# A change to a kernel

A Trainium2 kernel in raw Bass. Each change is traced through the code before it is run; then its result is given, and at the end why.

## The inputs

From the reference program:

~~~python
D_MODEL = 1024
BATCH = 1
SEQ = 256
DEPTH = 2
GRID_W = 64
CTX_LEN = 256
N_EVEN = (DEPTH + 1) // 2
N_ODD = DEPTH // 2
N_MOD = 6
A_HEAD_DIM = 64
A_WIDTH = D_MODEL // 2
A_HEADS = A_WIDTH // A_HEAD_DIM
DECAY_RANK = 64
ICLR_RANK = 64
GATE_RANK = 128
DECAY_SCALE = math.exp(-0.5)
GN_EPS = 64e-5
A_PROJ = 3 * A_WIDTH + 2 * DECAY_RANK + 2 * ICLR_RANK + GATE_RANK
A_SPLITS = (A_WIDTH, 2 * A_WIDTH, 3 * A_WIDTH,
            3 * A_WIDTH + DECAY_RANK, 3 * A_WIDTH + 2 * DECAY_RANK,
            3 * A_WIDTH + 2 * DECAY_RANK + ICLR_RANK, 3 * A_WIDTH + 2 * DECAY_RANK + 2 * ICLR_RANK)
B_WIDTH = D_MODEL // 2
B_BLOCK_DIM = 64
B_BLOCKS = B_WIDTH // B_BLOCK_DIM
CONV_W = 4
LRU_C = 8.0
EVEN_PROJ = A_PROJ + 2 * B_WIDTH
EVEN_MIX = A_WIDTH + B_WIDTH
C_QK_DIM = 64
C_V_DIM = 2 * C_QK_DIM
C_HEADS = D_MODEL // C_V_DIM
C_WIDTH = C_HEADS * C_V_DIM
Q_BLOCK = 128
ROPE_BASE = 10000.0
N_KEYS = 128
N_EXPERTS = N_KEYS * N_KEYS
PEER_HEADS = 8
PEER_QDIM = 256
~~~

The reference program's inputs, by name, type and shape:

~~~text
x: float32 [1, 256, 1024]
c: float32 [1, 1024]
ctx: float32 [1, 256, 1024]
c_ctx: float32 [1024]
w_mod: float32 [2, 1024, 6144]
b_mod: float32 [2, 6144]
even_w_in: float32 [1, 1024, 2944]
even_mu: float32 [1, 1920]
even_w_out: float32 [1, 1024, 1024]
rwkv_w0: float32 [1, 2, 512]
rwkv_w_up: float32 [1, 2, 64, 512]
rwkv_a0: float32 [1, 2, 512]
rwkv_a_up: float32 [1, 2, 64, 512]
rwkv_g_up: float32 [1, 128, 512]
rwkv_k_k: float32 [1, 512]
rwkv_k_a: float32 [1, 512]
rwkv_r_k: float32 [1, 8, 64]
rwkv_ln_w: float32 [1, 512]
rwkv_ln_b: float32 [1, 512]
lru_conv_w: float32 [1, 4, 512]
lru_conv_b: float32 [1, 512]
lru_wa: float32 [1, 2, 8, 64, 64]
lru_ba: float32 [1, 2, 512]
lru_wx: float32 [1, 2, 8, 64, 64]
lru_bx: float32 [1, 2, 512]
lru_lam: float32 [1, 2, 512]
attn_w_qkv: float32 [1, 1024, 3072]
attn_q_g: float32 [1, 64]
attn_k_g: float32 [1, 64]
attn_lam_q1: float32 [1, 64]
attn_lam_k1: float32 [1, 64]
attn_lam_q2: float32 [1, 64]
attn_lam_k2: float32 [1, 64]
attn_sub_g: float32 [1, 128]
attn_w_o: float32 [1, 1024, 1024]
peer_w_q: float32 [2, 1024, 2048]
peer_keys: float32 [2, 2, 128, 128]
peer_u: float32 [2, 16384, 1024]
peer_v: float32 [2, 16384, 1024]
~~~

## The kernel

This version passes the check below. Parts that the changes do not touch are left out, as marked.

~~~python
import math
from contextlib import ExitStack
import numpy as np
import concourse.bass as bass
from concourse import mybir
F32 = mybir.dt.float32
U32 = mybir.dt.uint32
ALU = mybir.AluOpType
ACT = mybir.ActivationFunctionType
AX = mybir.AxisListType.X
P = 128
D = 1024
KD = D // P
TILES = 4
TOK = TILES * P
SEG = TOK // 2
HEADS = 8
HD = 64
AW = HEADS * HD
# ... lines 20 to 23 left out
MOD_CHUNKS = 6 * D // 512
FIRST_CHUNKS = 2 * D // 512
GROUPS = 4
# ... lines 27 to 37 left out
TOPK = 16
NKEYS = 128
LAM_INIT = 0.8 - 0.6 * math.exp(-0.3)
# ... lines 41 to 43 left out
    def __init__(self, eng, sem):
        self.eng, self.sem, self.n = eng, sem, 0
# ... lines 46 to 51 left out
    def __init__(self, nc, psum=True):
        self.nc, self.stack, self.handles = nc, ExitStack(), []
        Phase.made += 1
        if psum:
            self.ps = self.stack.enter_context(nc.psum_tensor(f"psum_{Phase.made}", [P, 8, 512], F32))
    def sb(self, name, shape, dt=F32):
        return self.stack.enter_context(self.nc.sbuf_tensor(f"{name}_{Phase.made}", shape, dt))
    def sems(self, *names):
        new = [self.nc.alloc_semaphore(f"{n}_{Phase.made}") for n in names]
        self.handles += new
        return new
# ... lines 63 to 101 left out
def modulation(nc, a, ident, X, scol, sel, z, zT, wring, spare, modcol, load_next):
    HALVES, RING = 2 * FIRST_CHUNKS, MOD_RING
# ... lines 104 to 110 left out
        scolz = spare[:, 2, 0:32 * KD].rearrange("p (k c) -> p k c", k=KD)
        ss = ph.sb("ss", [P, TILES])
        ps = ph.ps
        c_in, sel_in, b_in, scol_zero, scol_done, tanh_done, half_done, silu_done, part_mm, acc_done, sums_mm, row_done, col_mm, col_done = ph.sems(
            "c_in", "sel_in", "b_in", "scol_zero", "scol_done", "tanh_done", "half_done", "silu_done", "part_mm", "acc_done", "sums_mm", "row_done", "col_mm", "col_done")
# ... lines 116 to 239 left out
def shift_scale_act(nc, modcol, layer, zT, source, ks, segs, done=None):
# ... lines 241 to 249 left out
def groups(nc, bank, scol, weight, ks):
    for i, k in enumerate(ks):
        g = 32 * (k % GROUPS)
        m = nc.tensor.matmul(bank[g:g + 32], scol[:, k], weight[:, i], start=(k < GROUPS), stop=(k >= KD - GROUPS))
    return m
LRU_CHUNKS = [(0, c) for c in range(FIRST_CHUNKS, MOD_CHUNKS)]
LATE_CHUNKS = MOD_CHUNKS - FIRST_CHUNKS
def keep_busy(nc, bank, ident, rhs, count):
    for _ in range(count):
        nc.tensor.matmul(bank, ident, rhs, start=True, stop=True)
# ... lines 260 to 262 left out
def plus_one(n):
    return 1.0 if n // 2 in (SCALE1, SCALE2) else 0.0
def row_of(mod, layer, seg, part):
    return mod[layer, seg, part * D:(part + 1) * D].partition_broadcast(P)
def project_and_recur(nc, a, ident, zT, paR, rkv, kk, low, xb, gateF, wmod, wmod_in, wring, w_in, gw, gcol, gate_in,
                      yT, mod, scol, sel, rows, row_out):
    RING, PADS, BANKS, SEGW, SLOTS, HALF_RING = IN_RING, 3, 3, SEG + 4, len(row_out), 2
    CONVS, FIRST_A, UNITS = 4, IN_CHUNKS - A_CHUNKS, 8
# ... lines 271 to 275 left out
    with Phase(nc) as ph:
# ... lines 277 to 287 left out
        scolz = ph.sb("scolz", [P, KD, 32])
# ... lines 289 to 293 left out
        ps = ph.ps
        turn_mm, turned, ss_done, std_done = ph.sems("turn_mm", "turned", "ss_done", "std_done")
        c_in, mm_done, evac_done, pad_used, own, zero_done = ph.sems(
            "c_in", "mm_done", "evac_done", "pad_used", "prj_dve", "zero_done")
        scol_zero, scol_ready, part_mm, acc_done, sums_mm, row_done = ph.sems(
            "scol_zero", "scol_ready", "part_mm", "acc_done", "sums_mm", "row_done")
# ... lines 300 to 303 left out
        with nc.Block() as block:
# ... lines 305 to 387 left out
            def _(act):
                act.wait_ge(zero_done, 1)
                def evacuate(i):
# ... lines 391 to 397 left out
                    bank = ps[:, i % BANKS].rearrange("p (s t) -> p s t", s=2)
# ... lines 399 to 538 left out
def rwkv_scan(nc, a, ident, low, rkv, kk, O, KT, rows_out):
    UNITS = [(0, 0), (1, 1), (0, 1), (1, 0), (0, 2), (1, 3), (0, 3), (1, 2)]
    NU = len(UNITS)
# ... lines 542 to 544 left out
    with Phase(nc) as ph:
# ... lines 546 to 571 left out
        X = ph.sb("X", [P, HEADS, HD])
# ... lines 573 to 579 left out
        ps = ph.ps
# ... lines 581 to 605 left out
        with nc.Block() as block:
# ... lines 607 to 615 left out
            def _(pe):
# ... lines 617 to 623 left out
                def sums(n):
# ... lines 625 to 646 left out
                def scores(n, side, banks, ready, pair):
                    for h in (2 * pair, 2 * pair + 1):
                        i = 2 * (h // 4) + h % 2
                        m = nc.tensor.matmul(ps[:, banks[i], place(h):place(h) + 256], side[half(h), n % 2, pair], qrF[half(h), n % 2, pair],
                                             start=True, stop=True)
                        if pair % 2:
                            m.then_inc(ready, 1)
# ... lines 654 to 778 left out
            def _(act):
# ... lines 780 to 789 left out
                def sums(n):
# ... lines 791 to 811 left out
                for d in range(2):
                    rows = slice(HD * d, HD * d + HD)
# ... lines 814 to 895 left out
            def _(dve):
# ... lines 897 to 931 left out
                for n, (d, t) in enumerate(UNITS):
# ... lines 933 to 948 left out
                    def turn_off_blocks(g):
                        dve.wait_ge(y_done, 2 * (LEVELS * n + LEVELS - 2) + g + 1)
                        for lo in (0, HD):
                            at = lambda x: slice(lo + x.start, lo + x.stop)
# ... lines 953 to 1013 left out
def rwkv_finish(nc, a, ident, low, rkv, O, KT, yT, modcol, scol, sel):
    with Phase(nc) as ph:
        rows = ph.sb("rows", [P, 2, AW])
# ... lines 1017 to 1026 left out
        scolz = ph.sb("scolz", [P, KD, 32])
# ... lines 1028 to 1030 left out
        scol_zero, scol_ready, o_read, part_mm, acc_done, rsum_mm, rsum_done, row_done, b_in, col_mm, col_done, row_own = ph.sems(
            "scol_zero", "scol_ready", "o_read", "part_mm", "acc_done", "rsum_mm", "rsum_done", "row_done", "b_in", "col_mm", "col_done", "row_own")
        ps = ph.ps
        shift_in, sq_done, sum_done, gt_done = ph.sems("shift_in", "sq_done", "sum_done", "gt_done")
        c_in, th_done, sg_done, o_mm, g_mm, var_done, std_done, rk_done, bonus_done, tr_mm, ev_done, own, pool_own = ph.sems(
# ... lines 1036 to 1149 left out
def out_and_experts(nc, a, layer, ident, tiles, weight, yT, X, mod, home, ahead=None, after=None):
    RING, DIAGS, AHEAD = 8, 4, 2
    NT = len(tiles)
# ... lines 1153 to 1159 left out
    NU = len(tiles) * HEADS
    SEGS = sorted({t // 2 for t in tiles})
    seg_of = lambda i: SEGS.index(tiles[i] // 2)
    col = lambda i: slice(P * (tiles[i] % NT), P * (tiles[i] % NT) + P)
    PROJ_BANK = lambda i: 4 + 2 * (i % 2)
    HALF = P // 2
    upper, lower = slice(0, HALF), slice(HALF, P)
# ... lines 1167 to 1169 left out
    with Phase(nc) as ph:
        h, scores, ring, w_q, bc, hcur, gate, sums, qT = home
        hT = yT
        keys = ph.sb("keys", [P, 2, NKEYS])
# ... lines 1174 to 1184 left out
        at = ph.sb("at", [P, 2, TOPK], U32)
# ... lines 1186 to 1200 left out
        ps = ph.ps
        q_mm, q_done, s_mm, s_done = ph.sems("q_mm", "q_done", "s_mm", "s_done")
        k_in, wf_in, wq0_in, wq1_in, g2_in = ph.sems("k_in", "wf_in", "wq0_in", "wq1_in", "g2_in")
        g1_in, bc_in = ph.sems("g1_first", "g1_second"), ph.sems("bc_first", "bc_second")
        wq_in = (wq0_in, wq1_in)
        w_in = ahead[1] if ahead else ph.sems(*[f"wout_in{k}" for k in range(KD)])
        proj_mm, ps_read, x_done, ss_done, mean_done, std_done, h_done, tr_mm, ev_done, table_done, out_own = ph.sems(
            "proj_mm", "ps_read", "x_done", "ss_done", "mean_done", "std_done", "h_done", "tr_mm", "ev_done", "table_done", "out_own")
        (c_in, routed, max_done, exp_done, dot_done, gelu_done, diag_done, mm_done, out_done, h_ready, added, route_own, unit_own,
         tile_own, pad_done) = ph.sems(
            "c_in", "routed", "max_done", "exp_done", "dot_done", "gelu_done", "diag_done", "mm_done", "out_done", "h_ready", "added",
            "route_own", "unit_own", "tile_own", "pad_done")
        row_in = ph.sems(*[f"row_in{i}" for i in range(RING)])
# ... lines 1214 to 1220 stand in the diff
                if not ahead:
                    for k in range(KD):
                        sp.dma_start(w_out[k], weight[:, k]).then_inc(w_in[k], 16)
                for i, seg in enumerate(SEGS):
                    sp.dma_start(gate[:, i], row_of(mod, layer, seg, GATE1)).then_inc(g1_in[i], 16)
                    for j, part in enumerate((SHIFT2, SCALE2)):
                        sp.dma_start(bc[:, j, i], row_of(mod, layer, seg, part)).then_inc(bc_in[i], 16)
                    if i == 0:
                        for m in range(2):
                            sp.dma_start(w_q[:, m], a["w_q"][layer, m]).then_inc(wq_in[m], 16)
                        sp.dma_start(keys[:], a["keys"][:, layer]).then_inc(k_in, 16)
                        for m in range(2):
# ... lines 1233 to 1238 stand in the diff
                    sp.wait_ge(q_mm, 2 if c < 2 * AHEAD + 2 else c - 1)
                    sp.dma_start(w_q[:, c % 2], a["w_q"][layer, c % (2 * HEADS)]).then_inc(wq_in[c % 2], 16)
                if after:
                    nxt.sync(sp)
            @block.gpsimd
            def _(pool):
                for n in range(NU):
                    pool.wait_ge(routed, n + 1)
                    for j in range(TOPK):
                        s = n * TOPK + j
                        if s == RING - 1:
                            pool.wait_ge(q_mm, 2 * AHEAD)
# ... lines 1251 to 1258 left out
            def _(act):
# ... lines 1260 to 1279 left out
                def unit(n, slot, t0=0):
                    for j in range(TOPK):
                        if n_is_last(n):
                            nxt.scalar_row(act, (n - LAST) * TOPK + j)
                        if j == EXP_AT and n_routes(n):
                            act.wait_ge(max_done, n + 2)
                            nc.scalar.activation(ex[:], best[:], ACT.Exp, bias=nmax[:], accum_out=total[:]).then_inc(exp_done, 1)
                        if slot is not None and j in Q_COPY_AT:
                            copy_query(slot, Q_COPY_AT.index(j), t0)
                        act.wait_ge(dot_done, n * TOPK + j + 1)
# ... lines 1290 to 1292 left out
                def n_is_last(n):
                    return after is not None and isinstance(n, int) and n >= LAST
                def n_routes(n):
# ... lines 1296 to 1305 stand in the diff
                    nc.scalar.activation(sums[upper, 0:512], ps[upper, 0], ACT.Copy)
                    nc.scalar.activation(sums[upper, 512:D], ps[lower, 0], ACT.Copy)
                    nc.scalar.activation(sums[lower, 0:512], ps[lower, 1], ACT.Copy)
                    nc.scalar.activation(sums[lower, 512:D], ps[upper, 1], ACT.Copy).then_inc(out_done, 1)
                def root(i):
                    act.wait_ge(x_done, i + 1)
                    nc.scalar.activation(h[:, i], X[:, tiles[i]], ACT.Square, accum_out=ss[:, i:i + 1]).then_inc(ss_done, 1)
                    act.wait_ge(mean_done, i + 1)
                    nc.scalar.activation(ss[:, i:i + 1], ss[:, i:i + 1], ACT.Sqrt).then_inc(std_done, 1)
# ... lines 1315 to 1356 left out
                if NT > 2:
                    with act.Fori(1, NT - 1) as t:
                        with act.Fori(0, HEADS) as hd:
                            unit(t * HEADS + hd, None)
                        tile_end(t)
# ... lines 1362 to 1373 stand in the diff
                def query(slot, m, t0, lo, hi):
# ... lines 1375 to 1380 left out
                    if hi == KD:
                        i.then_inc(q_mm, 1)
                def score(slot, m, t0):
                    pe.wait_ge(q_done, slot * 2 + m + 1)
                    pe.wait_ge(s_done, slot * 2 + m - 1)
# ... lines 1386 to 1481 left out
            def _(dve):
# ... lines 1483 to 1566 left out
                def unit(i, n, scored=None):
# ... lines 1568 to 1572 left out
                    for j in range(TOPK):
# ... lines 1574 to 1578 left out
                        nc.vector.tensor_tensor_reduce(u, u, hcur[:], 1.0, 0.0, ALU.mult, ALU.add,
                                                       dots[:, j:j + 1]).then_inc(dot_done, 1)
# ... lines 1581 to 1584 left out
                        if isinstance(n, int) and after and n >= LAST:
                            if n == LAST and j == ADD_AT:
                                add(i - 1)
                            nxt.vector_row(dve, (n - LAST) * TOPK + j)
                    make_diag(n, TOPK - 2, step)
                    make_diag(n, TOPK - 1, step)
                    dve.wait_ge(diag_done, n * TOPK + TOPK)
# ... lines 1592 to 1601 stand in the diff
                        unit(0, 0, 2 * AHEAD)
                    if after and i == NT - 1:
                        for n in range(LAST, NU):
# ... lines 1605 to 1611 left out
                add(NT - 1)
                if after:
                    nxt.vector_end(dve)
class NextProjection:
    CHUNKS = (2, 3, 0, 1, 4, 5)
# ... lines 1617 to 1628 stand in the diff
        held = flat[:, tiles[-1] * D:(tiles[-1] + 1) * D]
        self.rope = held[:, 0:4 * HD].rearrange("p (t b n) -> p t b n", t=2, b=2)
        self.tabs = held[:, 4 * HD:12 * HD].rearrange("p (s t b n) -> p s t b n", s=2, t=2, b=2)
        self.w = [h_w[:, 2 * D * i:2 * D * (i + 1)].rearrange("p (k n) -> p k n", k=GROUPS) for i in range(self.W_SLOTS)]
        self.w_ring = [ring[:, i].rearrange("p (k n) -> p k n", k=GROUPS) for i in range(8)]
        self.z = h_w[:, 6 * D:7 * D]
        self.sq = h_w[:, 6 * D:7 * D].rearrange("p (b n) -> p b n", b=2)
        self.nat = h_w[:, 7 * D:8 * D].rearrange("p (b n) -> p b n", b=2)
        self.t1, self.t2 = v[:, tiles[-1], 0:512], v[:, tiles[-1], 512:D]
# ... lines 1638 to 1643 stand in the diff
         self.head_done, self.v_done, self.fold_own, self.rope_own, self.late_zero, self.late_scol, self.late_mm, self.late_ev, self.late_done, self.late_own) = ph.sems(
            "rope_in", "gain_in", "half_mm", "group_mm", "z_sq", "z_mean", "z_std", "z_root", "z_done", "z_mm", "z_ev",
            "z_ev2", "sq_done", "red_done", "mean2_done", "std2_done", "root2_done", "nat_done", "turned_done", "head_mm",
            "head_done", "v_done", "fold_own", "rope_own", "late_zero", "late_scol", "late_part_mm", "late_ev", "late_half_done", "late_own")
        self.w_in = ph.sems(*[f"w_next_in{i}" for i in range(self.W_SLOTS)])
        self.tail_in = ph.sems(*[f"w_tail_in{i}" for i in range(5)])
        self.late_in = ph.sems(*[f"w_late_in{i}" for i in range(len(self.LATE_SLOTS))])
        self.groups = []
# ... lines 1652 to 1662 left out
        for n, c in enumerate(self.CHUNKS):
            last = 0
            for i, g in enumerate(self.of_chunk[n]):
                last = max(last + 1, ends[g] + 4)
# ... lines 1667 to 1678 left out
    def bank(self, g):
# ... lines 1680 to 1685 left out
    def sync(self, sp):
        a = self.a
        sp.wait_ge(self.q_mm, 2 * (HEADS + 2))
        sp.dma_start(self.rope, a["c_rope"]).then_inc(self.rope_in, 16)
        sp.dma_start(self.gain[:], a["qk_g"]).then_inc(self.gain_in, 16)
        sp.wait_ge(self.h_ready, TILES)
        for n in range(2 * len(self.CHUNKS)):
# ... lines 1693 to 1696 left out
                else:
                    sp.wait_ge(self.group_mm, self.of_chunk[used // 2][-1] + 1)
# ... lines 1699 to 1706 stand in the diff
        return by_pe[i], sum(1 for x in by_pe if x == by_pe[i])
    def late_slot(self, chunk, half):
        i = self.LATE_ORDER.index((chunk, half))
        return i, self.w_ring[self.LATE_SLOTS[i % len(self.LATE_SLOTS)]], i % len(self.LATE_SLOTS), 16 * (i // len(self.LATE_SLOTS) + 1)
    def gpsimd(self, pool):
        rows = TILES * HEADS * TOPK
        for i, (chunk, half) in enumerate(self.LATE_ORDER):
            if i < len(self.LATE_SLOTS):
                pool.wait_ge(self.mm_done, self.diags + rows - 8 + self.LATE_SLOTS[i] + 1)
            else:
                by_pe, count = self.late_before(i - len(self.LATE_SLOTS))
                pool.wait_ge(self.late_mm if by_pe else self.late_done, count)
            _, slot, s, _ = self.late_slot(chunk, half)
            pool.dma_start(slot, self.a["w_mod"][1, FIRST_CHUNKS + chunk, :, GROUPS * half:GROUPS * half + GROUPS]).then_inc(self.late_in[s], 16)
    def turn_z(self, pe, i, banks):
        pe.wait_ge(self.z_done, i + 1)
        for k in range(KD):
            m = self.nc.tensor.transpose(self.ps[:, banks[k // 4], (k % 4) * P:(k % 4) * P + P], self.z[:, k * P:(k + 1) * P], self.ident[:])
        m.then_inc(self.z_mm, 1)
# ... lines 1726 to 1764 left out
    def late_groups(self, pe, chunk, bank):
        for half in range(2):
            _, w, s, landed = self.late_slot(chunk, half)
            pe.wait_ge(self.late_in[s], landed)
            groups(self.nc, self.ps[:, bank], self.scolz, w, range(GROUPS * half, GROUPS * half + GROUPS)).then_inc(self.late_mm, 1)
    def tensor_end(self, pe):
        last = self.tiles[-1]
        for r in range(HEADS * TOPK, self.last_row + 1):
            self.tensor_row(pe, r)
# ... lines 1774 to 1781 stand in the diff
            if c == 5:
                pe.wait_ge(self.late_ev, 1)
            for k in range(KD):
# ... lines 1785 to 1787 left out
                else:
                    at = {(2, 0): 0, (2, 1): 1, (3, 0): 2, (3, 1): 3, (4, 0): 4}[c, half]
                    w = self.w_ring[at]
                    if k % 4 == 0:
                        pe.wait_ge(self.tail_in[at], 16)
                ins = self.nc.tensor.matmul(self.ps[:, bank], self.zT[:, last, k], w[:, k % 4], start=(k == 0), stop=(k == KD - 1))
            ins.then_inc(self.group_mm, 1)
# ... lines 1795 to 1801 stand in the diff
    def square_z(self, act, i):
# ... lines 1803 to 1805 left out
        self.nc.scalar.activation(out, self.X[:, self.tiles[i]], ACT.Square, accum_out=self.ss[:, i:i + 1]).then_inc(self.z_sq, 1)
    def root_z(self, act, which, n):
        act.wait_ge(self.z_mean, n)
        self.nc.scalar.activation(self.ss[:, which], self.ss[:, which], ACT.Sqrt).then_inc(self.z_std, 1)
    def make_z(self, act, i, n):
# ... lines 1811 to 1813 left out
        self.nc.scalar.activation(self.z, self.X[:, self.tiles[i]], ACT.Identity, scale=self.ss[:, i:i + 1]).then_inc(self.z_done, 1)
# ... lines 1815 to 1843 left out
    def scalar_row(self, act, r):
# ... lines 1845 to 1873 left out
        if r - 6 in self.scale_at:
            g = self.scale_at[r - 6]
            self.keep_heads(act, self.order(g), self.bank(g), self.groups[g][1], self.groups[g][2])
        if r in self.copy_at:
            g = self.copy_at[r]
            self.keep_values(act, g, self.bank(g), self.groups[g][1], self.groups[g][2])
# ... lines 1880 to 1885 stand in the diff
    def scalar_end(self, act):
        last, q0 = self.tiles[-1], len(self.heads_of)
        act.wait_ge(self.added, 4)
# ... lines 1889 to 1897 stand in the diff
                self.keep_values(act, g, b, c, last)
# ... lines 1899 to 1902 left out
                self.scale_heads(act, q, 5 + c - 2, b, range(HEADS))
# ... lines 1904 to 1910 stand in the diff
        dve.wait_ge(self.z_sq, n)
# ... lines 1912 to 1916 left out
        tt = self.nc.vector.tensor_tensor
# ... lines 1918 to 1939 left out
        tt, group = self.nc.vector.tensor_tensor, lambda x: x.rearrange("p (g d) -> p g d", d=HD)
# ... lines 1941 to 1988 left out
    def add_half(self, dve, chunk, half):
        i, w, s, landed = self.late_slot(chunk, half)
        dve.wait_ge(self.late_in[s], landed)
        step = 3 * (self.late_before(i)[1] - 1)
# ... lines 1993 to 2002 left out
        ins.then_inc(self.late_done, 1)
        dve.wait_ge(self.late_done, self.late_before(i)[1])
    def vector_end(self, dve):
        last, q0 = self.tiles[-1], len(self.heads_of)
        by_dve = [x for x in self.LATE_ORDER if x[0] >= self.PE_LATE]
        dve.wait_ge(self.added, 4)
        self.mean_z(dve, slice(3, 4), 4)
        self.invert_z(dve, slice(3, 4), 2)
        self.add_half(dve, *by_dve[0])
        dve.wait_ge(self.z_mm, 4)
        for k in range(4, KD):
            ins = self.nc.vector.tensor_scalar(self.zT[:, last, k], self.ps[:, 3, (k - 4) * P:(k - 3) * P], self.modcol[:, 1, 1, k, last // 2:last // 2 + 1],
# ... lines 2015 to 2024 stand in the diff
            self.invert_heads(dve, q, q + 1, 5 + n)
# ... lines 2026 to 2032 stand in the diff
    PART = 2 * D
    with Phase(nc) as ph:
        lams = ph.sb("lams", [P, 4, HD])
        sub_g = ph.sb("sub_g", [P, P])
        lp = ph.sb("lp", [P, 2, HD])
        ls = ph.sb("ls", [P, 2])
        nlam = ph.sb("nlam", [P, 1])
# ... lines 2040 to 2043 left out
        late_b = space[:, 3 * PART:3 * PART + D].rearrange("p (j n) -> p j n", n=512)
        late_row = space[:, 3 * PART + D:4 * PART].rearrange("p (j n) -> p j n", n=512)
        nmax = ph.sb("nmax", [P, 2, 2])
        tot = ph.sb("tot", [P, 2, 2])
        inv = ph.sb("inv", [P, 2, 2])
# ... lines 2049 to 2054 stand in the diff
        ones_done, late_mm, late_done, lb_in, late_out = ph.sems("ones_done", "late_mm", "late_done", "lb_in", "late_out")
        c_in, ls_done, lam_exp, s_mm, max_done, exp_done, a_done, at_mm, at_done, pv_mm, sq_done, o_done, var_done, std_done, on_done, ot_mm, ot_done, own = ph.sems(
            "c_in", "ls_done", "lam_exp", "s_mm", "max_done", "exp_done", "a_done", "at_mm", "at_done",
            "pv_mm", "sq_done", "o_done", "var_done", "std_done", "on_done", "ot_mm", "ot_done", "att_dve")
        pair = lambda u: slice(2 * (u % DEEP), 2 * (u % DEEP) + 2)
        with nc.Block() as block:
# ... lines 2061 to 2075 stand in the diff
                    h, t = u // 2, u % 2
                    if u >= DEEP:
                        pe.wait_ge(exp_done, 2 * (u - DEEP + 1))
                    for m in range(2):
                        rows = slice(HD * m, HD * m + HD)
                        i = nc.tensor.matmul(ps[:, 2 * (u % DEEP) + m], qT[rows, h, t * P:(t + 1) * P], kT[rows, h], start=True, stop=True)
                    i.then_inc(s_mm, 1)
                def values(u):
# ... lines 2084 to 2086 left out
                        pe.wait_ge(o_done, u)
                    for k in range(TILES):
# ... lines 2089 to 2116 stand in the diff
                        m = nc.tensor.transpose(ps[:, g, c * P:(c + 1) * P], o[:, g // 2, 4 * (g % 2) + c], ident[:])
# ... lines 2118 to 2125 stand in the diff
                    act.wait_ge(max_done, u + 1)
                    for m in range(2):
                        nc.scalar.activation(E[:, u % 2, m], ps[:, 2 * (u % DEEP) + m], ACT.Exp, scale=SCALE,
                                             bias=nmax[:, u % 2, m:m + 1], accum_out=tot[:, u % 2, m:m + 1]).then_inc(exp_done, 1)
                def squares(u):
                    act.wait_ge(pv_mm, u + 1)
                    if u >= 2:
# ... lines 2133 to 2143 stand in the diff
                    nc.scalar.activation(aT[:, u % 2].rearrange("p k t -> p (k t)"), ps[:, TURN], ACT.Copy).then_inc(at_done, 1)
                squares(NU - 1)
                act.wait_ge(var_done, 1)
                nc.scalar.activation(ss[:], ss[:], ACT.Sqrt).then_inc(std_done, 1)
                for g in range(4):
                    act.wait_ge(ot_mm, g + 1)
                    half = 4 * (g % 2)
                    nc.scalar.activation(oT[:, half:half + 4, (g // 2) * P:(g // 2 + 1) * P],
                                         ps[:, g].rearrange("p (c t) -> p c t", c=4), ACT.Copy).then_inc(ot_done, 1)
            @block.vector
            def _(dve):
# ... lines 2155 to 2166 stand in the diff
                    step(nc.vector.tensor_reduce(nm, ps[:, pair(u)], AX, ALU.max))
                    nc.vector.tensor_scalar(nm, nm, -SCALE, None, ALU.mult).then_inc(max_done, 1)
# ... lines 2169 to 2184 stand in the diff
                    if u >= 2:
                        dve.wait_ge(at_mm, u - 1)
                    if u >= 2:
                        dve.wait_ge(o_done, u - 1)
# ... lines 2189 to 2194 stand in the diff
                        copy_out(u - 1)
                copy_out(NU - 1)
                nc.vector.tensor_scalar(ss[:], ss[:], 1.0 / P, RMS_EPS, ALU.mult, ALU.add).then_inc(var_done, 1)
                dve.wait_ge(std_done, 1)
                step(nc.vector.reciprocal(ss[:], ss[:]))
                step(nc.vector.tensor_scalar(ss[:], ss[:], 1.0 - LAM_INIT, None, ALU.mult))
# ... lines 2201 to 2206 stand in the diff
        def sb(stack, name, shape):
            return stack.enter_context(nc.sbuf_tensor(name, shape, F32))
        ident = sb(ctx, "ident", [P, P])
        X = sb(ctx, "X", [P, TILES, D])
        scol = sb(ctx, "scol", [P, KD, 2])
        sel = sb(ctx, "sel", [P, 2])
        modcol = sb(ctx, "modcol", [P, 2, 2, KD, 2])
        wmod_in = [nc.alloc_semaphore(f"wmod1_in{i}") for i in range(MOD_RING)]
        latents = [2, 3]
        with ExitStack() as layer:
            yT = sb(layer, "yT", [P, KD, TOK])
# ... lines 2218 to 2247 left out
            bc_v, h_w = sb(layer, "bc_v", [P, 4 * D]), sb(layer, "h_w", [P, 8 * D])
            ring_, gate_acc = sb(layer, "ring", [P, 16 * D]), sb(layer, "gate_acc", [P, 4 * D])
            gate = gate_acc[:, 0:2 * D].rearrange("p (s d) -> p s d", s=2)
            sums, hcur = gate_acc[:, 2 * D:3 * D], gate_acc[:, 3 * D:4 * D]
            ring = ring_[:].rearrange("p (r d) -> p r d", d=2 * D)
# ... lines 2253 to 2256 left out
            qT = scores_qk[:, 0:2 * D].rearrange("p (h t) -> p h t", h=HEADS)
            kT = scores_qk[:, 2 * D:6 * D].rearrange("p (h t) -> p h t", h=HEADS)
            v = bc_v[:].rearrange("p (t d) -> p t d", t=TILES)
            mod_acc = gate_acc[:].rearrange("p (c n) -> p c n", n=512)
            def after(ph, *shared):
                return NextProjection(nc, a, ident, ph, yT, X, h_w, qT, kT, v, modcol, scol, mod_acc, MIX_ORDER, *shared)
# ... lines 2263 to 2276 stand in the diff
        stored, = ph.sems("stored")
        with nc.Block() as block:
            @block.sync
            def _(sp):
                for t in range(2):
                    sp.dma_start(out[0, t * P:(t + 1) * P], X[:, 2 + t]).then_inc(stored, 16)
                sp.wait_ge(stored, 32)
def arrays(v):
    c = np.ascontiguousarray
    chunks = lambda w, n: c(w.reshape(KD, P, w.shape[-1] // n, n).transpose(2, 1, 0, 3))
    rows = lambda w: c(w.reshape(KD, P, D).transpose(1, 0, 2))
# ... lines 2288 to 2290 left out
    for g, w in enumerate((v["lru_wa"][0], v["lru_wx"][0])):
        for b in range(8):
            at = (b % 2) * HD
# ... lines 2294 to 2335 left out
~~~

## The check

Each version is built for the chip and then run in the instruction-level simulator with its race detector on. The run must end, and the outputs must be finite and agree with the reference within bounds. A version can fail by a data race, a semaphore race, a deadlock, NaN or inf, wrong values, a read of memory that it has not written, or a refusal by the build. The simulator fills memory that was never written with NaN and refuses most reads of bytes that still belong to an earlier tile. The race detector takes semaphore waits and drains, with what follows from them, as order. Queue order serves between TensorE's matmuls and transposes, except in the row-tile case below; on another engine it does not order a compute instruction's write after an earlier compute instruction's read, whatever the distance. It also counts as data races, when nothing orders them, two engines on one PSUM bank and 32-partition quadrant, reads included; two matmuls from different row tiles of one tiling mode into one bank and quadrant; and two Pool instructions in which different Q7 cores both read or both write the same 16 partitions, the cores being counted from each operand's start partition. A wait on an engine's compute instruction covers its earlier compute instructions. Most reads of SBUF or PSUM bytes last written under another tensor's name are refused, padding included.

## Change 1, to the kernel above

~~~diff
--- before.py
+++ after.py
@@ -1214,7 +1214,7 @@
         eyes_done, = ph.sems("eyes_done")
         LAST = (NT - 1) * HEADS if after else NU
         if after:
-            nxt = after(ph, mm_done, added, h_ready, q_mm, s_done, keys, ring, DIAGS)
+            nxt = after(ph, mm_done, added, h_ready, q_mm, s_done, keys, ring, DIAGS, row_in)
         with nc.Block() as block:
             @block.sync
             def _(sp):
@@ -1233,6 +1233,8 @@
                             sp.dma_start(w_f[:, m], a["w_q"][layer, 2 + m]).then_inc(wf_in, 16)
                         sp.dma_start(iota[:], a["c_iota"]).then_inc(c_in, 16)
                 sp.wait_ge(x_done, NT)
+                if ahead:
+                    sp.wait_ge(ahead[2], 32)
                 for i, seg in enumerate(SEGS):
                     sp.dma_start(gate[:, i], row_of(mod, layer, seg, GATE2)).then_inc(g2_in, 16)
                 for c in range(2 * AHEAD, 2 * (HEADS + AHEAD)):
@@ -1296,10 +1298,9 @@
                     return not (n_is_last(n) and n == NU - 1)
                 def next_h(i):
                     nc.scalar.activation(hcur[:].unsqueeze(1), h[:, bass.ds(i, 1)], ACT.Copy).then_inc(h_ready, 1)
-                def tile_end(i, last=False):
-                    if not last:
-                        act.wait_ge(dot_done, (i + 1) * (HEADS * TOPK))
-                        next_h(i + 1)
+                def tile_end(i):
+                    act.wait_ge(dot_done, (i + 1) * (HEADS * TOPK))
+                    next_h(i + 1)
                     act.wait_ge(mm_done, (i + 1) * (HEADS * TOPK) + DIAGS)
                     if not (isinstance(i, int) and i == 0):
                         act.wait_ge(added, i)
@@ -1362,12 +1363,10 @@
                 if not after:
                     with act.Fori((NT - 1) * HEADS, NU) as n:
                         unit(n, None)
-                    tile_end(NT - 1, last=True)
                 else:
                     for n in range(LAST, NU):
                         unit(n, None)
                     nxt.scalar_left(act)
-                    tile_end(NT - 1, last=True)
                     nxt.scalar_end(act)
             @block.tensor
             def _(pe):
@@ -1592,10 +1591,19 @@
                 def add(i):
                     dve.sem_clear(tile_own)
                     tstep = Chain(dve, tile_own)
-                    dve.wait_ge(out_done, i + 1)
                     if i == 0:
                         dve.wait_ge(g2_in, 16 * len(SEGS))
-                    tstep(tt(sums[:], sums[:], gate[:, seg_of(i)], ALU.mult))
+                    if i == NT - 1:
+                        g = gate[:, seg_of(i)]
+                        dve.wait_ge(added, i)
+                        dve.wait_ge(mm_done, NU * TOPK + DIAGS)
+                        tt(sums[upper, 0:512], ps[upper, 0], g[upper, 0:512], ALU.mult)
+                        tt(sums[upper, 512:D], ps[lower, 0], g[lower, 512:D], ALU.mult)
+                        tt(sums[lower, 0:512], ps[lower, 1], g[lower, 0:512], ALU.mult)
+                        tstep(tt(sums[lower, 512:D], ps[upper, 1], g[upper, 512:D], ALU.mult))
+                    else:
+                        dve.wait_ge(out_done, i + 1)
+                        tstep(tt(sums[:], sums[:], gate[:, seg_of(i)], ALU.mult))
                     tt(X[:, tiles[i]], X[:, tiles[i]], sums[:], ALU.add).then_inc(added, 1)
                 for i in range(NT):
                     if i == 0:
@@ -1617,12 +1625,12 @@
     LAST_CHUNKS = (5, 2, 3, 4)
     Z_AT, MM_AT, MM_END = 9, 16, 124
     W_SLOTS, LATE_SLOTS = 3, (5, 6, 7)
-    PE_LATE = 3
-    LATE_ORDER = ((0, 0), (0, 1), (3, 0), (1, 0), (1, 1), (3, 1), (4, 0), (2, 0), (2, 1), (4, 1), (5, 0), (5, 1), (6, 0), (6, 1), (7, 0), (7, 1))
-    def __init__(self, nc, a, ident, ph, yT, X, h_w, qT, kT, v, modcol, scol, mod_acc, tiles, mm_done, added, h_ready, q_mm, s_done, keys, ring, diags):
+    PE_LATE = 2
+    LATE_ORDER = ((0, 0), (0, 1), (2, 0), (2, 1), (3, 0), (1, 0), (3, 1), (1, 1), (4, 0), (4, 1), (5, 0), (5, 1))
+    def __init__(self, nc, a, ident, ph, yT, X, h_w, qT, kT, v, modcol, scol, mod_acc, tiles, mm_done, added, h_ready, q_mm, s_done, keys, ring, diags, row_in):
         self.nc, self.a, self.ident, self.ps, self.X = nc, a, ident, ph.ps, X
         self.qT, self.kT, self.v, self.modcol, self.scol, self.mod_acc = qT, kT, v, modcol, scol, mod_acc
-        self.tiles, self.ring, self.diags = tiles, ring, diags
+        self.tiles, self.ring, self.diags, self.row_in = tiles, ring, diags, row_in
         self.mm_done, self.added, self.h_ready, self.q_mm, self.s_done = mm_done, added, h_ready, q_mm, s_done
         flat = yT[:].rearrange("p k n -> p (k n)")
         self.zT = flat.rearrange("p (t k n) -> p t k n", t=TILES, k=KD)
@@ -1638,6 +1646,8 @@
         self.scolz = keys[:].rearrange("p m n -> p (m n)").rearrange("p (k c) -> p k c", k=KD)
         self.gain = ph.sb("gain", [P, 2, HD])
         self.ss = ph.sb("ssz", [P, TILES])
+        self.junk = ph.sb("junk", [P, 1])
+        self.table_done, = ph.sems("sqrt_table_done")
         self.ssq = ph.sb("ssq", [P, 12, HEADS])
         (self.rope_in, self.gain_in, self.half_mm, self.group_mm, self.z_sq, self.z_mean, self.z_std, self.z_root, self.z_done, self.z_mm, self.z_ev,
          self.z_ev2, self.sq_done, self.red_done, self.mean_done, self.std_done, self.root_done, self.nat_done, self.turned_done, self.head_mm,
@@ -1699,8 +1709,11 @@
             k0 = GROUPS * (n % 2)
             sp.dma_start(self.w[n % self.W_SLOTS], a["w_qkv"][self.CHUNKS[n // 2], :, k0:k0 + GROUPS]).then_inc(self.w_in[n % self.W_SLOTS], 16)
         rows = TILES * HEADS * TOPK
+        sp.wait_ge(self.row_in[-1], 16 * (rows // len(self.row_in)))
         for i, (c, half) in enumerate(((2, 0), (2, 1), (3, 0), (3, 1), (4, 0))):
             sp.wait_ge(self.mm_done, self.diags + rows - 8 + i + 1)
+            if i == 2:
+                sp.wait_ge(self.late_in[1], 16)
             sp.dma_start(self.w_ring[i], a["w_qkv"][c, :, GROUPS * half:GROUPS * half + GROUPS]).then_inc(self.tail_in[i], 16)
     def late_before(self, i):
         by_pe = [x[0] < self.PE_LATE for x in self.LATE_ORDER[:i + 1]]
@@ -1774,8 +1787,9 @@
         pe.wait_ge(self.late_scol, 1)
         pe.wait_ge(self.head_done, len(self.heads_of))
         pe.wait_ge(self.v_done, 6)
+        keep_busy(self.nc, self.ps[:, 5], self.ident[:], self.X[:, 0, 0:512], 4)
+        self.turn_z(pe, 3, (2, 3))
         self.late_groups(pe, 0, 4)
-        self.turn_z(pe, 3, (2, 3))
         pe.wait_ge(self.z_ev, 4)
         pe.wait_ge(self.z_ev2, 1)
         for i, (g, c, bank) in enumerate(self.tail):
@@ -1795,7 +1809,6 @@
             if c == 5:
                 self.late_groups(pe, 1, 2)
             if c == 3:
-                self.late_groups(pe, 2, 3)
                 self.turn_heads(pe, len(self.heads_of), self.ps[:, self.tail[1][2]])
             if c == 4:
                 self.turn_heads(pe, len(self.heads_of) + 1, self.ps[:, self.tail[2][2]])
@@ -1880,6 +1893,7 @@
     def scalar_left(self, act):
         for r in range(HEADS * TOPK, self.last_row + 1):
             self.scalar_row(act, r)
+        self.nc.scalar.activation(self.junk[:], self.ident[:, 0:1], ACT.Sqrt).then_inc(self.table_done, 1)
     def late_copy(self, act, chunk, bank):
         act.wait_ge(self.late_mm, 2 * chunk + 2)
         self.nc.scalar.activation(self.mod_acc[:, chunk], self.ps[:, bank], ACT.Copy).then_inc(self.late_ev, 1)
@@ -1889,9 +1903,9 @@
         self.square_z(act, 3)
         self.root_z(act, slice(3, 4), 2)
         self.make_z(act, 3, 2)
-        self.late_copy(act, 0, 4)
         act.wait_ge(self.z_mm, 4)
         self.scaled_z(act, 3, range(4), (2, 3)).then_inc(self.z_ev, 1)
+        self.late_copy(act, 0, 4)
         for i, (g, c, bank) in enumerate(self.tail):
             b = self.ps[:, bank]
             if c >= 4:
@@ -1904,7 +1918,6 @@
             if c == 5:
                 self.late_copy(act, 1, 2)
             if c == 3:
-                self.late_copy(act, 2, 3)
                 self.keep_heads(act, q0, self.ps[:, self.tail[1][2]], 2, last)
         self.keep_heads(act, q0 + 1, self.ps[:, self.tail[2][2]], 3, last)
     def mean_z(self, dve, which, n):
@@ -2015,10 +2028,10 @@
                                                self.modcol[:, 1, 0, k, last // 2:last // 2 + 1], ALU.mult, ALU.add)
         ins.then_inc(self.z_ev2, 1)
         at = 1
-        for n in range(2):
-            for x in by_dve[at:at + 2 - n]:
+        for n, count in enumerate((3, 2)):
+            for x in by_dve[at:at + count]:
                 self.add_half(dve, *x)
-            at += 2 - n
+            at += count
             q = q0 + n
             self.reduce_heads(dve, q)
             self.mean_heads(dve, q, q + 1)
@@ -2026,7 +2039,7 @@
             self.gain_heads(dve, q)
         for x in by_dve[at:]:
             self.add_half(dve, *x)
-def attention(nc, a, ident, qT, kT, v, oT, mod, mod_acc, w_o, w_o_in, space):
+def attention(nc, a, ident, qT, kT, v, oT, mod, mod_acc, scol, gate2_out, w_o, w_o_in, space):
     NU = 2 * HEADS
     SCALE = HD ** -0.5
     DEEP, TURN, OUT = 3, 6, 7
@@ -2049,6 +2062,10 @@
         sq = ph.sb("sq", [P, 2, P])
         ss = ph.sb("ss", [P, 2, HEADS])
         ones = ph.sb("ones", [P, 32])
+        scolz = ph.sb("scolz", [P, KD, 32])
+        w_late = [space[:, 4 * PART + PART * i:4 * PART + PART * (i + 1)].rearrange("p (k n) -> p k n", k=GROUPS) for i in range(4)]
+        w_late_in = ph.sems(*[f"w_late_in{i}" for i in range(4)])
+        scol_zero, scol_ready, part_mm, part_done = ph.sems("scol_zero", "scol_ready", "part_mm", "part_done")
         rows_at = lambda x: x[2 * D:6 * D].rearrange("(j g n) -> g j n", g=GROUPS, n=512)
         one_done, = ph.sems("one_done")
         ps = ph.ps
@@ -2061,15 +2078,21 @@
             @block.sync
             def _(sp):
                 sp.dma_start(lams[:], a["lams"]).then_inc(c_in, 16)
-                sp.dma_start(sub_g[:], a["sub_g"]).then_inc(c_in, 16)
                 for g in range(GROUPS):
                     sp.dma_start(late_b[32 * g:32 * g + 32], rows_at(a["b_mod"][0, 1])[g].partition_broadcast(32)).then_inc(lb_in, 16)
+                sp.dma_start(sub_g[:], a["sub_g"]).then_inc(c_in, 16)
+                for i in range(4):
+                    sp.dma_start(w_late[i], a["w_mod"][1, MOD_CHUNKS - 2 + i // 2, :, GROUPS * (i % 2):GROUPS * (i % 2) + GROUPS]).then_inc(w_late_in[i], 16)
                 for k in range(KD):
                     sp.dma_start(w_o[:, k], a["w_o"][:, k]).then_inc(w_o_in[k], 16)
-                sp.wait_ge(late_done, LATE_CHUNKS // GROUPS)
+                sp.wait_ge(late_done, 2)
                 for g in range(GROUPS):
-                    sp.dma_start(rows_at(mod[1, 1])[g], late_row[32 * g:32 * g + 1]).then_inc(late_out, 16)
+                    n = 2 if g < 2 else 1
+                    sp.dma_start(rows_at(mod[1, 1])[g, 0:n], late_row[32 * g:32 * g + 1, 0:n]).then_inc(late_out, 16)
                 sp.wait_ge(late_out, 16 * GROUPS)
+                sp.wait_ge(late_done, 3)
+                for g in range(2, GROUPS):
+                    sp.dma_start(rows_at(mod[1, 1])[g, 1:2], late_row[32 * g:32 * g + 1, 1:2]).then_inc(gate2_out, 16)
             @block.tensor
             def _(pe):
                 def scores(u):
@@ -2089,28 +2112,40 @@
                         m = nc.tensor.matmul(ps[:, OUT, 0:P], aT[:, u % 2, k], v[:, k, h * P:(h + 1) * P],
                                              start=(k == 0), stop=(k == TILES - 1))
                     m.then_inc(pv_mm, 1)
-                def late(j):
-                    for g in range(GROUPS):
-                        m = nc.tensor.matmul(ps[32 * g:32 * g + 32, 6 + j], ones[:], mod_acc[:, GROUPS * j + g], start=True, stop=True)
+                def late(bank, chunks):
+                    for c in chunks:
+                        g = c % GROUPS
+                        m = nc.tensor.matmul(ps[32 * g:32 * g + 32, bank], ones[:], mod_acc[:, c], start=True, stop=True)
                     m.then_inc(late_mm, 1)
                 scores(0)
                 scores(1)
                 pe.wait_ge(ones_done, 1)
-                for j in range(LATE_CHUNKS // GROUPS):
-                    late(j)
-                pe.wait_ge(late_done, LATE_CHUNKS // GROUPS)
+                late(4, range(4))
+                late(5, range(4, 6))
                 for u in range(NU):
-                    if u + 2 < NU:
+                    if u >= 1 and u + 2 < NU:
                         scores(u + 2)
                     if u >= 1:
                         values(u - 1)
+                    if u == NU - 2:
+                        pe.wait_ge(exp_done, 2 * (NU - 2))
+                        pe.wait_ge(scol_ready, 1)
+                        for i in range(4):
+                            pe.wait_ge(w_late_in[i], 16)
+                            groups(nc, ps[:, 2 * ((NU - 3) % DEEP) + i // 2], scolz, w_late[i],
+                                   range(GROUPS * (i % 2), GROUPS * (i % 2) + GROUPS)).then_inc(part_mm, 1)
                     pe.wait_ge(a_done, u + 1)
                     if u >= 1:
                         pe.wait_ge(at_done, u)
                     for k in range(TILES):
                         m = nc.tensor.transpose(ps[:, TURN, k * P:(k + 1) * P], A[:, u % 2, k * P:(k + 1) * P], ident[:])
                     m.then_inc(at_mm, 1)
+                    if u == 0:
+                        pe.wait_ge(late_done, 2)
+                        scores(2)
                 values(NU - 1)
+                pe.wait_ge(part_done, 2)
+                late(5, range(6, 8))
                 for g in range(4):
                     pe.wait_ge(on_done, g // 2 + 1)
                     for c in range(4):
@@ -2118,8 +2153,6 @@
                     m.then_inc(ot_mm, 1)
             @block.scalar
             def _(act):
-                act.wait_ge(ls_done, 1)
-                nc.scalar.activation(ls[:], ls[:], ACT.Exp).then_inc(lam_exp, 1)
                 def softmax(u):
                     if u >= 2:
                         act.wait_ge(a_done, u - 1)
@@ -2133,11 +2166,17 @@
                         act.wait_ge(sq_done, u - 1)
                     nc.scalar.activation(sq[:, u % 2], ps[:, OUT, 0:P], ACT.Square, scale=inv[:, u % 2, 0:1], accum_out=ss[:, u % 2, u // 2:u // 2 + 1]).then_inc(sq_done, 1)
                 softmax(0)
+                act.wait_ge(ls_done, 1)
+                nc.scalar.activation(ls[:], ls[:], ACT.Exp).then_inc(lam_exp, 1)
                 for u in range(NU):
                     if u + 1 < NU:
                         softmax(u + 1)
                     if u >= 1:
                         squares(u - 1)
+                    if u == NU - 1:
+                        for c in range(2):
+                            act.wait_ge(part_mm, 2 * c + 2)
+                            nc.scalar.activation(mod_acc[:, 6 + c], ps[:, 2 * ((NU - 3) % DEEP) + c], ACT.Copy).then_inc(part_done, 1)
                     act.wait_ge(at_mm, u + 1)
                     if u >= 2:
                         act.wait_ge(pv_mm, u - 1)
@@ -2155,12 +2194,7 @@
                 step = Chain(dve, own)
                 tt = nc.vector.tensor_tensor
                 nc.vector.memset(ones[:], 1.0).then_inc(ones_done, 1)
-                dve.wait_ge(c_in, 32)
-                step(tt(lp[:], lams[:, 0:4:2], lams[:, 1:4:2], ALU.mult))
-                nc.vector.tensor_reduce(ls[:], lp[:], AX, ALU.add).then_inc(ls_done, 1)
-                dve.wait_ge(lam_exp, 1)
-                step(tt(nlam[:], ls[:, 1:2], ls[:, 0:1], ALU.subtract))
-                step(nc.vector.tensor_scalar(nlam[:], nlam[:], -LAM_INIT, None, ALU.add))
+                nc.vector.memset(scolz[:], 0.0).then_inc(scol_zero, 1)
                 def maxima(u):
                     nm = nmax[:, u % 2]
                     dve.wait_ge(s_mm, u + 1)
@@ -2169,16 +2203,23 @@
                 def copy_out(u):
                     dve.wait_ge(sq_done, u + 1)
                     nc.vector.scalar_tensor_tensor(o[:, u % 2, u // 2], ps[:, OUT, 0:P], inv[:, u % 2, 0:1], sub_g[:], ALU.mult, ALU.mult).then_inc(o_done, 1)
-                dve.wait_ge(lb_in, 16 * GROUPS)
-                for g in range(LATE_CHUNKS):
-                    if plus_one(FIRST_CHUNKS + g):
-                        b = late_b[32 * (g % GROUPS):32 * (g % GROUPS) + 32, g // GROUPS]
-                        step(nc.vector.tensor_scalar(b, b, plus_one(FIRST_CHUNKS + g), None, ALU.add))
-                for j in range(LATE_CHUNKS // GROUPS):
-                    dve.wait_ge(late_mm, j + 1)
-                    tt(late_row[:, j], ps[:, 6 + j], late_b[:, j], ALU.add).then_inc(late_done, 1)
+                def late_rows():
+                    dve.wait_ge(lb_in, 16 * GROUPS)
+                    for g in range(LATE_CHUNKS):
+                        if plus_one(FIRST_CHUNKS + g):
+                            b = late_b[32 * (g % GROUPS):32 * (g % GROUPS) + 32, g // GROUPS]
+                            step(nc.vector.tensor_scalar(b, b, plus_one(FIRST_CHUNKS + g), None, ALU.add))
+                    dve.wait_ge(late_mm, 2)
+                    tt(late_row[:, 0], ps[:, 4], late_b[:, 0], ALU.add).then_inc(late_done, 1)
+                    tt(late_row[0:HD, 1], ps[0:HD, 5], late_b[0:HD, 1], ALU.add).then_inc(late_done, 1)
                 maxima(0)
                 maxima(1)
+                dve.wait_ge(c_in, 16)
+                step(tt(lp[:], lams[:, 0:4:2], lams[:, 1:4:2], ALU.mult))
+                nc.vector.tensor_reduce(ls[:], lp[:], AX, ALU.add).then_inc(ls_done, 1)
+                dve.wait_ge(lam_exp, 1)
+                step(tt(nlam[:], ls[:, 1:2], ls[:, 0:1], ALU.subtract))
+                step(nc.vector.tensor_scalar(nlam[:], nlam[:], -LAM_INIT, None, ALU.add))
                 for u in range(NU):
                     b = u % 2
                     dve.wait_ge(exp_done, 2 * u + 2)
@@ -2189,6 +2230,11 @@
                     step(nc.vector.reciprocal(inv[:, b], tot[:, b]))
                     step(nc.vector.tensor_scalar(inv[:, b, 1:2], inv[:, b, 1:2], tot[:, b, 0:1], nlam[:], ALU.mult, ALU.mult))
                     nc.vector.scalar_tensor_tensor(A[:, b], E[:, b, 1], inv[:, b, 1:2], E[:, b, 0], ALU.mult, ALU.add).then_inc(a_done, 1)
+                    if u == 0:
+                        late_rows()
+                        dve.wait_ge(scol_zero, 1)
+                        nc.vector.tensor_copy(scolz[:, :, 0:1], scol[:, :, 1:2]).then_inc(scol_ready, 1)
+                        dve.wait_ge(c_in, 32)
                     if u + 2 < NU:
                         maxima(u + 2)
                     if u >= 1:
@@ -2201,6 +2247,8 @@
                 dve.wait_ge(o_done, NU)
                 for t in range(2):
                     tt(o[:, t], o[:, t], ss[:, t].unsqueeze(2).broadcast_to([P, HEADS, P]), ALU.mult).then_inc(on_done, 1)
+                dve.wait_ge(late_mm, 3)
+                tt(late_row[HD:P, 1], ps[HD:P, 5], late_b[HD:P, 1], ALU.add).then_inc(late_done, 1)
 def build(nc, a, out):
     mod = nc.dram_tensor("modulation_rows", [2, 2, 6 * D], F32, kind="Internal").ap()
     with ExitStack() as ctx:
@@ -2263,14 +2311,15 @@
             out_and_experts(nc, a, 0, ident, MIX_ORDER, a["w_out"], yT, X, mod, first, after=after)
             oT = yT[:, :, 0:SEG]
             w_o = h_w[:].rearrange("p (k d) -> p k d", k=KD)
+            gate2_out = nc.alloc_semaphore("gate2_out")
             w_o_in = [nc.alloc_semaphore(f"w_o_in{k}") for k in range(KD)]
-            attention(nc, a, ident, qT, kT, v, oT, mod, mod_acc, w_o, w_o_in, ring_[:])
+            attention(nc, a, ident, qT, kT, v, oT, mod, mod_acc, scol, gate2_out, w_o, w_o_in, ring_[:])
             n_scores = (2 * HEADS + 1) * 2 * NKEYS
             second = (scores_qk[:, n_scores:n_scores + 2 * D].rearrange("p (t d) -> p t d", t=2),
                       scores_qk[:, 0:n_scores].rearrange("p (u s n) -> p u s n", s=2, n=NKEYS), ring,
                       wq_view(scores_qk[:, n_scores + 2 * D:n_scores + 4 * D]), bc_v[:, 0:2 * D].rearrange("p (j s d) -> p j s d", j=2, s=1), hcur, gate, sums,
                       bc_v[:, 2 * D:2 * D + 2 * SEG].rearrange("p (m n) -> p m n", m=2))
-            out_and_experts(nc, a, 1, ident, latents, a["w_o"], oT, X, mod, second, ahead=(w_o, w_o_in))
+            out_and_experts(nc, a, 1, ident, latents, a["w_o"], oT, X, mod, second, ahead=(w_o, w_o_in, gate2_out))
         store(nc, X, out)
 def store(nc, X, out):
     with Phase(nc) as ph:
~~~

### Trace

1. The diff in order.
- `after(...)` gains `row_in`. With `ahead`, sp waits `gate2_out` for 32 before the GATE2 loads.
- `tile_end` loses `last`. DVE's last `add` multiplies PSUM banks 0 and 1 by `gate` directly.
- `PE_LATE` becomes 2 and `LATE_ORDER` has 12 entries. `junk` and `table_done` are added.
- sp gains waits on `row_in[-1]` and `late_in[1]`.
- PE gains `keep_busy` on bank 5, and `turn_z` precedes `late_groups(0, 4)`. The chunk 2 work moves to DVE, in counts 3 and 2.
- `attention` gains `scolz`, `w_late` in `space`, four new semaphores plus `w_late_in`, and chunks 6 and 7. It reorders the `c_in` loads and changes a wait to 16. The late rows use banks 4 and 5. Two final DMAs increment `gate2_out`.

2. Last `add`: are banks 0 and 1 complete, and is `sums` free? The wait is `mm_done >= NU * TOPK + DIAGS`, the value the removed Act call used. `wait_ge(added, i)` covers the previous read of `sums`. Each instruction has one PSUM input. The four writes are disjoint, and `tstep` waits on the last before X is updated. `scalar_end` waits `added >= 4` before it touches `mod_acc`, so removing Act's copies leaves nothing unordered here.

3. Late order: can Pool, PE and DVE lock? Three slots serve the indices 0 to 11.
- Index 3 (2,1) waits for PE count 1, index 4 (3,0) for PE 2, index 5 (1,0) for DVE 1, index 6 (3,1) for DVE 2, index 7 (1,1) for DVE 3, index 8 (4,0) for PE 3.
- DVE does (2,0) before `z_mm`, then (2,1), (3,0), (3,1). These need only PE's chunk 0, which follows `turn_z`.
- PE's chunk 1 needs indices 5 and 7, hence DVE 3, which DVE reaches before `reduce_heads`.
- DVE's (4,0) and (4,1) need PE 3 and DVE 4. Indices 10 and 11 need PE 4 and DVE 5.

All are reachable in these queues, so the printed lines give no cycle.

4. New sp waits. `rows` = 4*8*16 = 512, so `row_in[7]` should receive 64 fills, or 1024, which equals 16*(512//8). `late_in[1] >= 16` is met by Pool's first fill of that slot, which needs only `mm_done`. The second fill (index 4) is issued after PE has consumed the first, so it cannot help meet 16. Both waits can be satisfied.

5. `keep_busy` writes bank 5 after `head_done` and `v_done >= 6`. The bank assignments are left out, and so is `MIX_ORDER`, so whether X tile 0 is settled cannot be fully read. The last tile's tail covers chunks 5, 2, 3, 4 and all earlier heads are awaited; no conflict is visible.

6. Attention banks. `scores(u)` uses banks 2*(u%3) and the one after: u=0 banks 0,1; u=1 banks 2,3; u=2 banks 4,5. `late(4, ...)` and `late(5, ...)` precede `scores(2)`, which waits `late_done >= 2`. At u = 14 PE waits `exp_done >= 28`, which is softmax 13, so banks 2 and 3 are free; 2*(13%3) = 2. Each quadrant's first matmul has `start=True`. Act copies into chunks 6 and 7, and PE waits `part_done >= 2` before `late(5, range(6, 8))` and the final transposes. Bank 5's scores(14) were read before `a_done` reached 16. These uses are ordered.

7. Memory and values. `w_late` ends at 4*PART + 4*PART = 16*D, exactly the size of `ring_`. `scolz` is zeroed, `scol_zero` is awaited, and column 0 comes from `scol[:, :, 1:2]`, matching `mod[1, 1]`. Chunks 10 and 11 of `w_mod` match late indices 6 and 7. `late_row[0:HD, 1]` holds g = 0,1, and sp stores n = 2 only for those.

8. Does the `c_in` reordering keep the waits exact? sp issues:
- `sp.dma_start(lams[:], a["lams"]).then_inc(c_in, 16)`
- four `late_b` loads on `lb_in`
- `sp.dma_start(sub_g[:], a["sub_g"]).then_inc(c_in, 16)`

No sp wait stands between them, so both are in flight together. The old DVE code waited 32, the full total. The new code has, after `maxima(1)`, `dve.wait_ge(c_in, 16)` followed by `tt(lp[:], lams[:, 0:4:2], lams[:, 1:4:2], ALU.mult)`. The later wait for 32 stands after unit 0.

9. Can 16 be reached without all of `lams`? The Trainium skill's page "DMA: Bandwidth & Descriptors" says a DMA's 16 increments come from engines that finish independently, that completion is not FIFO per issuing engine, and that two DMAs in flight on one semaphore let a wait be filled by the later one's increments. For example, 12 from `lams` and 4 from `sub_g` make 16 while part of `lams` is missing; 16 from `sub_g` alone also does. The four loads between them use `lb_in` and order nothing. DVE's `s_mm` waits in `maxima` depend on PE and say nothing about these DMAs. The question does not close: a wait in this code can be met by different increments, and the read of `lams` rests on it.

10. The remaining place is the final DMAs into `gate2_out`. They read `late_row`, at `space[:, 3 * PART + D:4 * PART]`, the second half of ring slot 3, and attention does not wait for them. In the next phase sp waits `gate2_out >= 32`, but Pool's gathers wait `routed` and, from s = 7, `q_mm`. The first gather into slot 3 is s = 3. Queries 0 to 3 have their weights loaded before sp's wait, so that wait does not order that gather after the read. The phase exit and DVE's routing are left out, so this is a possible second fault, met later.

11. Lambda order: Act runs softmax(0), then waits `ls_done`; DVE sends `ls_done` after `maxima(1)`, which needs only `s_mm >= 2`. No deadlock precedes the fault of step 9.

12. Ranking: the `c_in >= 16` wait with two outstanding 16-increments is in the issue structure on every schedule and comes early in attention. The slot 3 overlap comes later and rests partly on unseen lines. The expected first failure is a semaphore race on `c_in`.

Verdict before the run: it fails with a semaphore race (chance of passing: 7 in 100).

### Result

The version failed with a semaphore race.

~~~text
SemaphoreRace: DVE (I-15871) waits for semaphore $138 c_in_6 >= 16, which can be met by SP (I-15369) (incremented it to 16) and also by SP (I-15374) (incremented it to 32): on hardware the wait may pass after either.
~~~

## Trying a fix

Steps 8 and 9 found this fault: on `c_in_6`, I-15369 (to 16) is the `lams` load and I-15374 (to 32) the `sub_g` load. A repair gives `sub_g` its own semaphore. Step 10's overlap is mended too: Pool's gathers wait for `gate2_out`.

~~~diff
--- before.py
+++ after.py
@@ -1245,4 +1245,6 @@
             @block.gpsimd
             def _(pool):
+                if ahead:
+                    pool.wait_ge(ahead[2], 32)
                 for n in range(NU):
                     pool.wait_ge(routed, n + 1)
@@ -2066,5 +2068,5 @@
         w_late = [space[:, 4 * PART + PART * i:4 * PART + PART * (i + 1)].rearrange("p (k n) -> p k n", k=GROUPS) for i in range(4)]
         w_late_in = ph.sems(*[f"w_late_in{i}" for i in range(4)])
-        scol_zero, scol_ready, part_mm, part_done = ph.sems("scol_zero", "scol_ready", "part_mm", "part_done")
+        scol_zero, scol_ready, part_mm, part_done, sub_in = ph.sems("scol_zero", "scol_ready", "part_mm", "part_done", "sub_in")
         rows_at = lambda x: x[2 * D:6 * D].rearrange("(j g n) -> g j n", g=GROUPS, n=512)
         one_done, = ph.sems("one_done")
@@ -2081,5 +2083,5 @@
                 for g in range(GROUPS):
                     sp.dma_start(late_b[32 * g:32 * g + 32], rows_at(a["b_mod"][0, 1])[g].partition_broadcast(32)).then_inc(lb_in, 16)
-                sp.dma_start(sub_g[:], a["sub_g"]).then_inc(c_in, 16)
+                sp.dma_start(sub_g[:], a["sub_g"]).then_inc(sub_in, 16)
                 for i in range(4):
                     sp.dma_start(w_late[i], a["w_mod"][1, MOD_CHUNKS - 2 + i // 2, :, GROUPS * (i % 2):GROUPS * (i % 2) + GROUPS]).then_inc(w_late_in[i], 16)
@@ -2235,5 +2237,5 @@
                         dve.wait_ge(scol_zero, 1)
                         nc.vector.tensor_copy(scolz[:, :, 0:1], scol[:, :, 1:2]).then_inc(scol_ready, 1)
-                        dve.wait_ge(c_in, 32)
+                        dve.wait_ge(sub_in, 16)
                     if u + 2 < NU:
                         maxima(u + 2)
~~~

`c_in` now receives only the 16 of `lams`, and `sub_in` only the 16 of `sub_g`, so each wait is the full total. Pool's wait for 32 on `gate2_out` also counts both of its DMAs, neither of which depends on the next phase, so it adds no cycle. One more semaphore is needed. The remaining risk is a fault later in attention or in the second expert phase, which the first message hid, partly in left-out lines. Chance of passing: 80 in 100.

The patched version passed the check.

The run confirms that the patched version passes as a whole, in the simulator and not on a chip. Separate `sub_in` and `c_in` cure the race, and the read of `lams` still does not wait for `sub_g`. No run tested the Pool hunk alone. Its need, called "Step 10's overlap", rests on left-out lines. Its wait stands before every gather, also into slots 0 to 2, so it orders more than the doubt about slot 3 asks for, and it can give up their overlap with the last stores where no left-out line already ordered them.

## Why change 1 failed

The deciding rule is the one that the Trainium skill's page "DMA: Bandwidth & Descriptors" gives: where two loads on one semaphore are in flight together, a wait on it for one load's count can be filled by the other's increments, and so does not say that a given one has landed. Before the change both loads were on `c_in` too, but `dve.wait_ge(c_in, 32)` was that full total. On a chip the lowered wait could let DVE compute lambda from stale `lams` bytes; no chip run is shown.

The trace in hindsight. The trace's verdict was right, by the right cause. Steps 8 and 9 decided it, and both hold. Step 5 leaned on left-out bank assignments and `MIX_ORDER`; step 10 on the unseen phase exit and routing.

The doubt of step 10 concerns the last two DMAs, which read `late_row` in ring slot 3. The patched version makes Pool wait for both before its gathers, so its pass does not show whether left-out lines already ordered them. The same pass shows no deadlock in the late order of step 3 and no reported conflict from `keep_busy` in step 5.

To carry over. When a wait on a semaphore shared by several DMAs is lowered from the full total to let one load's consumer start early, check whether every other load on that semaphore is either counted in full by the wait, or ordered after the wait or after the increments that it counts; if one is not, the partial count does not identify which load has landed.
